# A change to a kernel

A Trainium2 kernel in Tile for eight cores. Each change is traced through the code before it is run; then its result is given, and at the end why.

## The inputs

From the reference program:

~~~python
D_MODEL = 1024
BATCH = 1
SEQ = 512
DEPTH = 2
N_MIXERS = 2
HEAD_SIZE = 64
N_HEADS = D_MODEL // HEAD_SIZE
DECAY_LORA = max(32, int(round(D_MODEL ** 0.5 * 1.8 / 32)) * 32)
AAA_LORA = max(32, int(round(D_MODEL ** 0.5 * 1.8 / 32)) * 32)
GATE_LORA = max(32, int(round(D_MODEL ** 0.8 * 0.6 / 32)) * 32)
D_FF = int(round(8 * D_MODEL / 3 / 256)) * 256
CONV_WIDTH = 31
N_RWKV = (DEPTH + 1) // 2
N_CONV = DEPTH // 2
RMS_EPS = 1e-6
LN_EPS = 1e-5
GN_EPS = 64e-5
L2_EPS = 1e-12
kernel_name = 'hybrid_rwkv7_conformer_macaron'
_first_inputs = setup_float32
_narrow_inputs = setup_float32
~~~

## The kernel

This version passes the check below. Parts that the changes do not touch are left out, as marked.

~~~python
import numpy as np
from concourse import mybir
import concourse.bass as bass
BF = mybir.dt.bfloat16
F32 = mybir.dt.float32
ACT = mybir.ActivationFunctionType
OP = mybir.AluOpType
AX = ("core_a", "core_b", "hbm")
D = 1024
KT = 8
HT = 256
NQ = 2
F_LOC = 352
FT = [(0, 128), (128, 128), (256, 96)]
CDEC = float(np.exp(-0.5))
def input_shard_spec():
    return {
        "ffn_w_gate": (None, None, None, AX),
        "ffn_w_up": (None, None, None, AX),
        "ffn_w_down": (None, None, None, AX),
        "rwkv_w_rkv": (None, None, None, AX),
        "rwkv_w0": (None, AX),
# ... lines 23 to 41 left out
        "final_norm": (AX,),
    }
def _consts():
    ident = np.eye(128, dtype=np.float32)
    s = np.arange(64)
    strict = (s[None, :] > s[:, None]).astype(np.float32)
    incl = (s[None, :] >= s[:, None]).astype(np.float32)
    m_main = np.tile(np.concatenate([strict, incl], 1), (2, 1))
    m_b = np.tile(strict, (2, 1))
    m_a = np.tile(strict.T, (2, 1))
    blk = np.kron(np.eye(2, dtype=np.float32), np.ones((64, 64), np.float32))
    return np.concatenate([ident, m_main, m_b, m_a, blk], 1)
def kernel(tc, ins, outs):
    nc = tc.nc
    from contextlib import ExitStack
    with ExitStack() as es:
        wp = es.enter_context(tc.sbuf_pool(name="w", bufs=1))
        tp = es.enter_context(tc.sbuf_pool(name="t", bufs=2))
        fp = es.enter_context(tc.sbuf_pool(name="f", bufs=2))
        up = es.enter_context(tc.sbuf_pool(name="u", bufs=1))
        pA = es.enter_context(tc.psum_pool(name="pa", bufs=5))
        pS = es.enter_context(tc.psum_pool(name="ps", bufs=3))
        _body(tc, nc, ins, outs, wp, tp, fp, up, pA, pS)
def _body(tc, nc, ins, outs, wp, tp, fp, up, pA, pS):
    V, S, G, PE = nc.vector, nc.scalar, nc.gpsimd, nc.tensor
    def wt(shape, dt, name):
        return wp.tile(shape, dt, name=name)
    def tt(shape, dt, tag):
        return tp.tile(shape, dt, tag=tag, name=tag)
    def psA(shape, dt=F32):
        return pA.tile(shape, dt, tag="A", name="pA")
    def psS(shape, dt=F32):
        return pS.tile(shape, dt, tag="S", name="pS")
    pid = nc.sync.partition_id()
    xn = up.tile([128, 4, D], BF, tag="xn", name="xn")
    for t in range(4):
        eng = nc.sync if t % 2 == 0 else nc.scalar
        eng.dma_start(out=xn[:, t, :], in_=ins["x"][0, t * 128 : (t + 1) * 128, :])
    cst_d = nc.inline_tensor(_consts(), name="consts")
    cstf = wt([128, 512], F32, "cstf")
    nc.scalar.dma_start(out=cstf[:], in_=cst_d[:, :])
    prow = wt([64, 128], BF, "prow")
    mrow = wt([56, 128], BF, "mrow")
    nc.scalar.dma_start(out=mrow[48:56, :], in_=ins["norm_gains"][0, 0, :].rearrange("(k c) -> k c", c=128))
    wg, wu, wd = {}, {}, {}
    def load_gu(l, i):
        a = fp.tile([128, KT, F_LOC], BF, tag="wg", name=f"wg{l}{i}")
        b = fp.tile([128, KT, F_LOC], BF, tag="wu", name=f"wu{l}{i}")
        ga = ins["ffn_w_gate"][l, i].rearrange("(k p) f -> p k f", p=128)
        ua = ins["ffn_w_up"][l, i].rearrange("(k p) f -> p k f", p=128)
        for k in range(0, KT, 2):
            nc.sync.dma_start(out=a[:, k : k + 2, :], in_=ga[:, k : k + 2, :])
            nc.sync.dma_start(out=b[:, k : k + 2, :], in_=ua[:, k : k + 2, :])
        wg[l, i], wu[l, i] = a, b
    def load_d(l, i):
        src = ins["ffn_w_down"][l, i].rearrange("(r f) c -> r f c", f=F_LOC)
        for f, (o, n) in enumerate(FT):
            t = fp.tile([128, 8, 128], BF, tag=f"wd{f}", name=f"wd{l}{i}{f}")
            nc.sync.dma_start(out=t[0:n], in_=src[:, o : o + n, :].rearrange("r p c -> p r c"))
            wd[l, i, f] = t
    load_gu(0, 0)
    xs = wt([128, 4, 128], BF, "xs")
    nc.sync.dma_start(
        out=xs[:],
        in_=ins["x"][0].rearrange("(t p) d -> p t d", p=128)[:, :, bass.ds(pid * 128, 128)],
    )
    prm = {}
    row = [0]
    def prow_load(name, ap, n):
        prm[name] = row[0]
        nc.sync.dma_start(out=prow[row[0] : row[0] + n, :], in_=ap)
        row[0] += n
    prow_load("ng", ins["norm_gains"].rearrange("l i d -> (l i) d")[:, bass.ds(pid * 128, 128)], 6)
    load_d(0, 0)
    nc.sync.dma_start(out=mrow[0:48, :], in_=ins["rwkv_mu"][0].rearrange("i (k c) -> (i k) c", c=128))
    for nm in ("w0", "a0", "k_k", "k_a"):
        prow_load(nm, ins["rwkv_" + nm][:, :], 1)
    prow_load("r_k", ins["rwkv_r_k"].rearrange("o h n -> o (h n)"), 1)
# ... lines 120 to 130 left out
        2,
    )
    NR = row[0]
    wrkv = wt([128, 3, KT, 128], BF, "wrkv")
    for i in range(3):
        nc.sync.dma_start(out=wrkv[:, i], in_=ins["rwkv_w_rkv"][0, i].rearrange("(k p) c -> p k c", p=128))
    wl = wt([128, KT, 96], BF, "wl")
    wl2 = wt([128, KT, 96], BF, "wl2")
    G.memset(wl[:], 0.0)
    nc.sync.dma_start(out=wl[:, :, 0:8], in_=ins["rwkv_w1"][0].rearrange("(k p) c -> p k c", p=128))
    nc.sync.dma_start(out=wl[:, :, 32:40], in_=ins["rwkv_a1"][0].rearrange("(k p) c -> p k c", p=128))
    nc.sync.dma_start(out=wl[:, :, 64:84], in_=ins["rwkv_g1"][0].rearrange("(k p) c -> p k c", p=128))
    w2t = wt([64, 128], BF, "w2t")
    a2t = wt([64, 128], BF, "a2t")
    g2t = wt([80, 2, 128], BF, "g2t")
    nc.sync.dma_start(out=w2t[:], in_=ins["rwkv_w2"][0])
    nc.sync.dma_start(out=a2t[:], in_=ins["rwkv_a2"][0])
    nc.sync.dma_start(out=g2t[:], in_=ins["rwkv_g2"][0].rearrange("(q j) c -> q j c", j=2))
    rwo = wt([128, KT, 128], BF, "rwo")
    nc.sync.dma_start(out=rwo[:], in_=ins["rwkv_w_out"][0].rearrange("(k p) c -> p k c", p=128))
    load_gu(0, 1)
    load_d(0, 1)
    load_gu(1, 0)
    load_d(1, 0)
    wci = wt([128, KT, 2, 128], BF, "wci")
    wci_src = ins["conv_w_in"][0].rearrange("(k p) (two c) -> p k two c", p=128, two=2)
    for two in range(2):
        nc.sync.dma_start(out=wci[:, :, two, :], in_=wci_src[:, :, two, bass.ds(pid * 128, 128)])
    cwo = wt([128, KT, 128], BF, "cwo")
    nc.sync.dma_start(out=cwo[:], in_=ins["conv_w_out"][0].rearrange("(k p) c -> p k c", p=128))
    load_gu(1, 1)
    load_d(1, 1)
    ident = wt([128, 128], BF, "ident")
    V.tensor_copy(ident[:], cstf[:, 0:128])
    m_main = wt([128, 128], BF, "m_main")
    m_b = wt([128, 64], BF, "m_b")
    m_a = wt([128, 64], BF, "m_a")
    blk = wt([128, 128], BF, "blk")
    blkm = wt([128, 128], BF, "blkm")
    bcol = wt([128, 2], BF, "bcol")
    ones = wt([128, 128], BF, "ones")
    V.memset(ones[:], 1.0)
    onesf = wt([128, 2], F32, "onesf")
# ... lines 174 to 179 left out
    gfull = wt([128, KT], F32, "gfull")
    def col(name, j=0):
        c = prm[name] + j
        return prmT[:, c : c + 1]
    XG = [[wt([128, KT, HT], BF, f"xg{b}{q}") for q in range(NQ)] for b in range(2)]
    HG = [[[wt([128, KT, HT], BF, f"hg{b}{q}{f}") for f in range(3)] for q in range(NQ)] for b in range(1)]
    SSG = [[wt([128, 8, 2], F32, f"ssg{b}{q}") for q in range(NQ)] for b in range(2)]
    LW = [wt([64, HT], BF, f"lw{q}") for q in range(NQ)]
    LA = [wt([64, HT], BF, f"la{q}") for q in range(NQ)]
    LG = [wt([80, 2, HT], BF, f"lg{q}") for q in range(NQ)]
    CSG = [wt([128, 8, 4], F32, f"csg{q}") for q in range(NQ)]
    FG = [wt([128, 2, 8, 128], BF, f"fg{q}") for q in range(NQ)]
# ... lines 192 to 194 left out
    NSEM = 60
    with tc.collective(replica_groups=[list(range(8))], shared_outs=shared, sems=NSEM) as cc:
        sem_i = [0]
        def send(pairs):
            sem = cc.sems[sem_i[0]]
            sem_i[0] += 1
            tot = 0
            for dst, src, pat, kw in pairs:
                tot += cc.remote_dma_broadcast_einops(dst, src, remote_sem=sem, repeat=pat, **kw)
            cc.wait_inc(sem, tot, acquire=[p[0] for p in pairs])
        AG = "R p f -> S p R f"
        def rsqrt_small(src, n, mul, eps, tag):
            a = tt([128, n], F32, tag + "a")
            V.tensor_scalar(a[:], src, mul, eps, OP.mult, OP.add)
            r = tt([128, n], F32, tag + "r")
            G.tensor_tensor(r[:], a[:], nhalf[:, 0:n], OP.pow)
            return r
        def bcast_tok(r, tag):
            dg = tt([128, HT], BF, tag + "d")
            for j in range(2):
                V.tensor_scalar(dg[:, j * 128 : (j + 1) * 128], ident[:], r[:, j : j + 1], None, OP.mult)
            p = psS([128, HT])
            PE.matmul(p[:], ones[:], dg[:], start=True, stop=True)
            o = tt([128, HT], BF, tag + "b")
            S.copy(o[:], p[:])
            return o
        def send_norm(b, q, gcol):
            xg = tt([128, HT], BF, "xgs")
            V.tensor_scalar(xg[:], xr[q][:], gcol, None, OP.mult)
            send([(XG[b][q][:], xg[:], AG, {})])
            return ss_exchange(b, q)
        def ss_exchange(b, q):
# ... lines 227 to 234 left out
            st = tt([128, 2], F32, "sst")
            V.tensor_reduce(st[:], SSG[b][q][:].rearrange("p r j -> p j r"), mybir.AxisListType.X, OP.add)
            return rsqrt_small(st[:], 2, 1.0 / D, 1e-6, "rs")
        def gu(l, i, q, xg, rb, hb):
            for f, (o, n) in enumerate(FT):
                p = psA([128, 2, HT])
                for w, m in ((wg, 0), (wu, 1)):
                    for k in range(KT):
                        PE.matmul(p[0:n, m, :], w[l, i][:, k, o : o + n], xg[:, k, :], start=(k == 0), stop=(k == KT - 1))
                s = tt([128, 2, HT], BF, "gu_s")
                V.tensor_tensor(s[0:n], p[0:n], rb[0:n].unsqueeze(1).to_broadcast([n, 2, HT]), OP.mult)
                sg = tt([128, HT], BF, "gu_g")
                S.activation(sg[0:n], s[0:n, 0, :], ACT.Silu)
                h = tt([128, HT], BF, "gu_h")
                V.tensor_tensor(h[0:n], sg[0:n], s[0:n, 1, :], OP.mult)
                dst = HG[hb][q][f]
                send([(dst[0:n], h[0:n], AG, {})])
        def dn(l, i, q, hb):
            p = psA([128, HT])
            for f, (o, n) in enumerate(FT):
                for r in range(8):
                    PE.matmul(
                        p[:],
                        wd[l, i, f][0:n, r, :],
                        HG[hb][q][f][0:n, r, :],
                        start=(f == 0 and r == 0),
                        stop=(f == 2 and r == 7),
                    )
            V.scalar_tensor_tensor(xr[q][:], p[:], 0.5, xr[q][:], OP.mult, OP.add)
        pg = psS([128, 64], BF)
        PE.transpose(pg[:, 0:56], mrow[:], ident[0:56, 0:56])
        V.tensor_copy(muT[:], pg[:, 0:56])
        V.tensor_copy(gfull[:], pg[:, 48:56])
        rb0 = []
        for q in range(NQ):
# ... lines 270 to 280 left out
                        S.activation(XG[0][q][:, kk, :], p[:, k, :], ACT.Copy, scale=gfull[:, kk : kk + 1])
            ss = tt([128, 2], F32, "ssl")
            for j in range(2):
                junk = tt([128, D], BF, "M")
                S.activation(junk[:], xn[:, 2 * q + j, :], ACT.Square, accum_out=ss[:, j : j + 1])
            r = rsqrt_small(ss[:], 2, 1.0 / D, 1e-6, "rs")
            rb0.append(bcast_tok(r, "rb"))
        for q in range(NQ):
            gu(0, 0, q, XG[0][q], rb0[q], 0)
        for q in range(NQ):
            p = psS([128, HT], BF)
            for j in range(2):
                PE.transpose(p[:, j * 128 : (j + 1) * 128], xs[:, 2 * q + j, :], ident[:])
            V.tensor_copy(xr[q][:], p[:])
        pp = psS([128, 64], BF)
        PE.transpose(pp[:, 0:NR], prow[0:NR, :], ident[0:NR, 0:NR])
        V.tensor_copy(prmT[:, 0:NR], pp[:, 0:NR])
        V.tensor_copy(m_main[:], cstf[:, 128:256])
        V.tensor_copy(m_b[:], cstf[:, 256:320])
        V.tensor_copy(m_a[:], cstf[:, 320:384])
        V.tensor_copy(blk[:], cstf[:, 384:512])
        V.tensor_scalar(blkm[:], cstf[:, 384:512], 1.0 / 64, None, OP.mult)
        V.tensor_copy(bcol[:, 0:1], cstf[:, 384:385])
        V.tensor_copy(bcol[:, 1:2], cstf[:, 448:449])
        V.memset(d0[:], 1.0)
        V.memset(d0[:, :, 0:1], 0.0)
        hw0 = wt([128, 1], F32, "hw0")
# ... lines 308 to 312 left out
        V.tensor_scalar(hbg[:], col("cb_in", 1), 0.5, None, OP.mult)
        V.tensor_scalar(oka[:], col("k_a"), -1.0, 1.0, OP.mult, OP.add)
        for q in range(NQ):
            dn(0, 0, q, 0)
            if q == 0:
                rs1 = []
            rs1.append(send_norm(1, q, col("ng", 1)))
        mu3 = muT[:, 0:48].rearrange("p (i k) -> p i k", k=KT)
        wrkv2 = up.tile([128, 3, KT, 128], BF, tag="w2", name="wrkv2")
# ... lines 322 to 324 left out
        for (c0, c1), m in (((0, 32), 1), ((32, 64), 4), ((64, 96), 5)):
# ... lines 326 to 329 left out
        HN = up.tile([128, KT, 2 + 512], BF, tag="xn", name="hn")
        V.memset(HN[:, :, 0:2], 0.0)
        st = [dict() for _ in range(NQ)]
        def rkv(q):
            d = st[q]
            rb = bcast_tok(rs1[q], "rb")
            c0 = 2 + HT * q
            for kb in range(2):
                V.tensor_tensor(
                    HN[:, kb * 4 : kb * 4 + 4, c0 : c0 + HT],
                    XG[1][q][:, kb * 4 : kb * 4 + 4, :],
                    rb[:].unsqueeze(1).to_broadcast([128, 4, HT]),
                    OP.mult,
                )
            def mix(p, wa, wb):
                for k in range(KT):
                    PE.matmul(p, wa(k), HN[:, k, c0 : c0 + HT], start=(k == 0), stop=False)
                for k in range(KT):
                    PE.matmul(p, wb(k), HN[:, k, c0 - 1 : c0 - 1 + HT], start=False, stop=(k == KT - 1))
            pl = psA([96, HT])
            mix(pl[:], lambda k: wl[:, k, :], lambda k: wl2[:, k, :])
            lt = tt([96, HT], BF, "lt")
            S.activation(lt[0:8], pl[0:8], ACT.Tanh)
            V.tensor_copy(lt[32:40], pl[32:40])
            gt = tt([96, HT], BF, "gt")
            S.activation(gt[64:84], pl[64:84], ACT.Tanh, scale=0.5)
            V.tensor_scalar(lt[64:84], gt[64:84], 0.5, 0.5, OP.mult, OP.add)
            send([
                (LW[q][:], lt[0:8], "R p f -> S (R p) f", {}),
                (LA[q][:], lt[32:40], "R p f -> S (R p) f", {}),
                (LG[q][:], lt[64:84], "R (p j) f -> S (R p) j f", {"sizes": {"j": 2}}),
            ])
            for i, nm in ((1, "k"), (0, "r"), (2, "v")):
                p = psA([128, HT])
                mix(p[:], lambda k: wrkv[:, i, k, :], lambda k: wrkv2[:, i, k, :])
                s = tt([128, HT], BF, nm + "_s")
                S.copy(s[:], p[:])
                d[nm] = s
                if nm == "k":
                    k2 = tt([128, HT], BF, "k2")
                    S.activation(k2[:], p[:], ACT.Square, scale=col("k_k"))
                    kk = tt([128, HT], BF, "kk")
                    V.tensor_scalar(kk[:], p[:], col("k_k"), None, OP.mult)
                    d["k2"], d["kk"] = k2, kk
        def expand_heads(r, tag):
            e = tt([128, 2, 2, 64], BF, tag + "e")
            V.tensor_copy(e[:], r[:].rearrange("p (j h) -> p j h", j=2).unsqueeze(3).to_broadcast([128, 2, 2, 64]))
            p = psS([128, HT])
            for j in range(2):
                PE.matmul(p[:, j * 128 : (j + 1) * 128], e[:, j], ident[:], start=True, stop=True)
            return p
        def tok_heads(sq, rhs):
            p = psS([128, 4])
            for j in range(2):
                PE.matmul(p[:, 2 * j : 2 * j + 2], sq[:, j * 128 : (j + 1) * 128], rhs, start=True, stop=True)
            return p
        def prep(q):
# ... lines 387 to 406 left out
            P = tt([128, 4, 64], BF, "P")
            Pi = tt([128, 4, 64], BF, "Pi")
            PL = tt([128, 4], F32, "PL")
# ... lines 410 to 427 left out
            AR = tt([128, 4, 2, 64], BF, "AR")
# ... lines 429 to 432 left out
            BK = tt([128, 4, 2, 64], BF, "BK")
            V.tensor_tensor(BK[:, :, 0, :], bb[:].rearrange("p (c t) -> p c t", t=64), Pi[:], OP.mult)
            V.tensor_tensor(BK[:, :, 1, :], km[:].rearrange("p (c t) -> p c t", t=64), Pi[:], OP.mult)
            BL = tt([128, 4, 128], BF, "BL")
# ... lines 437 to 447 left out
        def units():
            for c in range(4):
                for h in range(2):
                    yield c, h, 64 * h, 2 * c + h
        Sf = wt([128, 9, 64], F32, "Sf")
        Sb = wt([128, 9, 64], BF, "Sb")
        def scan(q):
            d = st[q]
            AR, BK, BL, PL = d["AR"], d["BK"], d["BL"], d["PL"]
# ... lines 457 to 462 left out
                PE.transpose(pb[:, c, :], BL[:, c, :], ident[:])
            for c, h, o, u in units():
                PE.transpose(pt[o : o + 64, c, :], AR[o : o + 64, c, 0, :], ident[o : o + 64, o : o + 64])
            X = tt([128, 4, 128], BF, "X")
            UV = tt([128, 4, 2, 64], BF, "UV")
            BH = tt([128, 4, 2, 64], BF, "BH")
            S.copy(UV[64:128].rearrange("p c h j -> p c (h j)"), pv[64:128])
            S.copy(X[:, :, 0:64], pt[:])
            V.tensor_copy(BH[:].rearrange("p c h j -> p c (h j)"), pb[:])
            M = tt([128, 2, 4, 128], BF, "M")
            for hh in range(2):
                pm = psA([128, 4, 128])
                for c, h, o, u in units():
# ... lines 476 to 485 left out
            for c, h, o, u in units():
                PE.matmul(pab[o : o + 64, 0, c, :], BK[o : o + 64, c, 0, :], AR[o : o + 64, c, 0, :], start=True, stop=True)
                PE.matmul(pab[o : o + 64, 1, c, :], AR[o : o + 64, c, 0, :], BK[o : o + 64, c, 0, :], start=True, stop=True)
            AB = tt([128, 2, 4, 64], BF, "AB")
            V.tensor_tensor(AB[:, 0], pab[:, 0], m_b[:].unsqueeze(1).to_broadcast([128, 4, 64]), OP.mult)
            V.tensor_tensor(AB[:, 1], pab[:, 1], m_a[:].unsqueeze(1).to_broadcast([128, 4, 64]), OP.mult)
            pv = psA([128, 4, 64])
            for c, h, o, u in units():
                PE.matmul(pv[o : o + 64, c, :], M[64:128, h, c, 0:64], UV[64:128, c, h, :], start=True, stop=True)
            S.copy(X[:, :, 64:128], pv[:])
            W = tt([64, 2, 4, 64], BF, "W")
            for lv in range(6):
                last = lv == 5
                if not last:
                    px = psA([128, 4, 128])
                    for c, h, o, u in units():
                        PE.matmul(px[o : o + 64, c, :], AB[o : o + 64, 0, c, :], X[o : o + 64, c, :], start=True, stop=True)
                    pn = psA([128, 2, 4, 64])
                    for c, h, o, u in units():
                        PE.matmul(pn[o : o + 64, 0, c, :], AB[o : o + 64, 1, c, :], AB[o : o + 64, 0, c, :], start=True, stop=True)
                        if lv < 4:
                            PE.matmul(pn[o : o + 64, 1, c, :], AB[o : o + 64, 0, c, :], AB[o : o + 64, 1, c, :], start=True, stop=True)
                    ABn = tt([128, 2, 4, 64], BF, "AB")
                    if lv < 4:
                        S.copy(ABn[:], pn[:])
                    else:
                        S.copy(ABn[:, 0], pn[:, 0])
                    Xn = tt([128, 4, 128], BF, "X")
                    V.tensor_tensor(Xn[:], px[:], X[:], OP.add)
                    X, AB = Xn, ABn
                else:
# ... lines 517 to 524 left out
            pG = psA([128, 4, 64])
            for c, h, o, u in units():
                PE.matmul(pG[o : o + 64, c, :], W[:, h, c, :], BH[0:64, c, h, :], start=True, stop=True)
            GT = tt([128, 4, 64], BF, "GT")
            S.copy(GT[:], pG[:])
            pQ = psA([128, 4, 64])
            for c, h, o, u in units():
                PE.matmul(pQ[o : o + 64, c, :], W[:, h, c, :], M[0:64, h, c, 64:128], start=True, stop=True)
            Q = tt([128, 4, 64], BF, "Q")
            V.tensor_tensor(Q[:], pQ[:], AR[:, :, 1, :], OP.add)
            for c in range(4):
                g = 4 * q + c
# ... lines 537 to 570 left out
            yg = tt([128, HT], BF, "yg")
            V.tensor_tensor(yg[:], yn[:], d["g"][:], OP.mult)
            send([(XG[0][q][:], yg[:], AG, {})])
        rkv(0)
        rkv(1)
        prep(0)
        prep(1)
        rs2 = []
        for q in range(NQ):
            scan(q)
        for q in range(NQ):
            p = psA([128, HT])
            for k in range(KT):
                PE.matmul(p[:], rwo[:, k, :], XG[0][q][:, k, :], start=(k == 0), stop=(k == KT - 1))
            V.tensor_tensor(xr[q][:], xr[q][:], p[:], OP.add)
            rs2.append(send_norm(1, q, col("ng", 2)))
        def ffn(l, i, xb, rs, hb, nxt):
            rbs = [bcast_tok(rs[q], "rb") for q in range(NQ)]
            for q in range(NQ):
                gu(l, i, q, XG[xb][q], rbs[q], hb)
            out = []
            for q in range(NQ):
                dn(l, i, q, hb)
                out.append(nxt(q))
            return out
        dgs = up.tile([128, 31, 128], BF, tag="w2", name="dgs")
        for j in range(31):
            G.tensor_scalar(dgs[:, j, :], ident[:], col("cdw", j), None, OP.mult)
        rs3 = ffn(0, 1, 1, rs2, 0, lambda q: send_norm(0, q, col("ng", 3)))
        rs4 = ffn(1, 0, 0, rs3, 0, lambda q: send_norm(1, q, col("ng", 4)))
        HC = wt([128, 32 + 512], BF, "hc")
        V.memset(HC[:, 0:32], 0.0)
        def conv_in(q):
            rb = bcast_tok(rs4[q], "rb")
            p = psA([128, 2, HT])
            for m in range(2):
                for k in range(KT):
                    PE.matmul(p[:, m, :], wci[:, k, m, :], XG[1][q][:, k, :], start=(k == 0), stop=(k == KT - 1))
            s = tt([128, 2, HT], BF, "gu_s")
            V.tensor_tensor(s[:], p[:], rb[:].unsqueeze(1).to_broadcast([128, 2, HT]), OP.mult)
            th = tt([128, HT], BF, "gu_g")
            S.activation(th[:], s[:, 1, :], ACT.Tanh, bias=hbg[:], scale=0.5)
            gt = tt([128, HT], BF, "gu_h")
            V.tensor_scalar(gt[:], th[:], 0.5, 0.5, OP.mult, OP.add)
            V.scalar_tensor_tensor(
                HC[:, 32 + HT * q : 32 + HT * (q + 1)], s[:, 0, :], col("cb_in", 0), gt[:], OP.add, OP.mult
            )
        def conv_dw(q):
            p = psA([128, HT])
            for j in range(31):
                o = 2 + j + HT * q
                PE.matmul(p[:], dgs[:, j, :], HC[:, o : o + HT], start=(j == 0), stop=(j == 30))
            y = tt([128, HT], F32, "th")
            S.activation(y[:], p[:], ACT.Identity, bias=col("cdw_b"))
            y2 = tt([128, HT], F32, "lw")
            S.activation(y2[:], y[:], ACT.Square)
            pst = psS([128, 4])
            for j in range(2):
                PE.matmul(pst[:, j : j + 1], y[:, j * 128 : (j + 1) * 128], onesf[:, 0:1], start=True, stop=True)
                PE.matmul(pst[:, 2 + j : 3 + j], y2[:, j * 128 : (j + 1) * 128], onesf[:, 0:1], start=True, stop=True)
            cs = tt([128, 4], F32, "cs")
            V.tensor_copy(cs[:], pst[:])
            send([(CSG[q][:], cs[:], AG, {})])
            ct = tt([128, 4], F32, "ct")
            V.tensor_reduce(ct[:], CSG[q][:].rearrange("p r j -> p j r"), mybir.AxisListType.X, OP.add)
            mv = tt([128, 4], F32, "mv")
            V.tensor_scalar(mv[:], ct[:], 1.0 / D, None, OP.mult)
            m2 = tt([128, 2], F32, "m2")
            V.tensor_tensor(m2[:], mv[:, 0:2], mv[:, 0:2], OP.mult)
            vv = tt([128, 2], F32, "vv")
            V.tensor_tensor(vv[:], mv[:, 2:4], m2[:], OP.subtract)
            V.tensor_scalar(vv[:], vv[:], 0.0, 1e-5, OP.max, OP.add)
            rr = tt([128, 4], F32, "rr")
            G.tensor_tensor(rr[:, 0:2], vv[:], nhalf[:, 0:2], OP.pow)
            V.scalar_tensor_tensor(rr[:, 2:4], mv[:, 0:2], -1.0, rr[:, 0:2], OP.mult, OP.mult)
            dg = tt([128, 4, 128], BF, "X")
            for j in range(4):
                V.tensor_scalar(dg[:, j, :], ident[:], rr[:, j : j + 1], None, OP.mult)
            pb = psS([128, 4, 128])
            PE.matmul(pb[:].rearrange("p a b -> p (a b)"), ones[:], dg[:].rearrange("p a b -> p (a b)"), start=True, stop=True)
            z = tt([128, HT], F32, "cl")
            V.tensor_tensor(z[:], y[:], pb[:, 0:2, :].rearrange("p a b -> p (a b)"), OP.mult)
            V.tensor_tensor(z[:], z[:], pb[:, 2:4, :].rearrange("p a b -> p (a b)"), OP.add)
            sl = tt([128, HT], BF, "yn")
            S.activation(sl[:], z[:], ACT.Silu, bias=col("cln_b"), scale=col("cln_g"))
            send([(XG[0][q][:], sl[:], AG, {})])
        def conv_out(q):
            p = psA([128, HT])
            for k in range(KT):
                PE.matmul(p[:], cwo[:, k, :], XG[0][q][:, k, :], start=(k == 0), stop=(k == KT - 1))
            V.scalar_tensor_tensor(xr[q][:], p[:], col("cb_out"), xr[q][:], OP.add, OP.add)
            return send_norm(1, q, col("ng", 5))
        conv_in(0)
        conv_in(1)
        conv_dw(0)
        conv_dw(1)
        rs5 = [conv_out(0), conv_out(1)]
        def final(q):
            xf = tt([128, HT], BF, "xgs")
            V.tensor_scalar(xf[:], xr[q][:], col("fin"), None, OP.mult)
            r = ss_exchange(0, q)
            p = psS([128, 2, 128], BF)
            for j in range(2):
                PE.transpose(p[:, j, :], xf[:, j * 128 : (j + 1) * 128], ident[:])
            fo = tt([128, 2, 128], BF, "fo")
            V.tensor_scalar(fo[:, 0, :], p[:, 0, :], r[:, 0:1], None, OP.mult)
            S.activation(fo[:, 1, :], p[:, 1, :], ACT.Copy, scale=r[:, 1:2])
            send([(FG[q][:], fo[:], "R p j c -> S p j R c", {})])
            nc.sync.dma_start(
                out=outs[0][0, q * HT : (q + 1) * HT, :].rearrange("(j p) d -> p j d", p=128),
                in_=FG[q][:].rearrange("p j r c -> p j (r c)"),
            )
        ffn(1, 1, 1, rs5, 0, final)
~~~

## The check

Each version is built for the chip and then run in the instruction-level simulator with its race detector on. The run must end, and the outputs must be finite and agree with the reference within bounds. A version can fail by a data race, a semaphore race, a deadlock, NaN or inf, wrong values, a read of memory that it has not written, or a refusal by the build. The simulator fills memory that was never written with NaN and refuses most reads of bytes that still belong to an earlier tile. Tile gives a tile its slot at its first write; tiles of one tag take their slots in the order in which the code first writes them, while other ready work may be reordered; a deadlock over slots is found when the kernel is built.

## Change 1, to the kernel above

~~~diff
--- before.py
+++ after.py
@@ -42,7 +42,6 @@
         "final_norm": (AX,),
     }
 def _consts():
-    ident = np.eye(128, dtype=np.float32)
     s = np.arange(64)
     strict = (s[None, :] > s[:, None]).astype(np.float32)
     incl = (s[None, :] >= s[:, None]).astype(np.float32)
@@ -50,61 +49,90 @@
     m_b = np.tile(strict, (2, 1))
     m_a = np.tile(strict.T, (2, 1))
     blk = np.kron(np.eye(2, dtype=np.float32), np.ones((64, 64), np.float32))
-    return np.concatenate([ident, m_main, m_b, m_a, blk], 1)
+    return np.concatenate([m_main, m_b, m_a, blk], 1)
 def kernel(tc, ins, outs):
     nc = tc.nc
     from contextlib import ExitStack
     with ExitStack() as es:
         wp = es.enter_context(tc.sbuf_pool(name="w", bufs=1))
         tp = es.enter_context(tc.sbuf_pool(name="t", bufs=2))
+        qp = es.enter_context(tc.sbuf_pool(name="q", bufs=1))
         fp = es.enter_context(tc.sbuf_pool(name="f", bufs=2))
         up = es.enter_context(tc.sbuf_pool(name="u", bufs=1))
-        pA = es.enter_context(tc.psum_pool(name="pa", bufs=5))
-        pS = es.enter_context(tc.psum_pool(name="ps", bufs=3))
-        _body(tc, nc, ins, outs, wp, tp, fp, up, pA, pS)
-def _body(tc, nc, ins, outs, wp, tp, fp, up, pA, pS):
+        pA = es.enter_context(tc.psum_pool(name="pa", bufs=4))
+        pS = es.enter_context(tc.psum_pool(name="ps", bufs=4))
+        _body(tc, nc, ins, outs, wp, tp, qp, fp, up, pA, pS)
+def _body(tc, nc, ins, outs, wp, tp, qp, fp, up, pA, pS):
     V, S, G, PE = nc.vector, nc.scalar, nc.gpsimd, nc.tensor
     def wt(shape, dt, name):
         return wp.tile(shape, dt, name=name)
     def tt(shape, dt, tag):
         return tp.tile(shape, dt, tag=tag, name=tag)
+    def t1(shape, dt, tag):
+        return qp.tile(shape, dt, tag=tag, name=tag)
     def psA(shape, dt=F32):
         return pA.tile(shape, dt, tag="A", name="pA")
     def psS(shape, dt=F32):
         return pS.tile(shape, dt, tag="S", name="pS")
     pid = nc.sync.partition_id()
+    ident = wt([128, 128], BF, "ident")
+    G.memset(ident[:], 0.0)
+    G.affine_select(
+        out=ident[:], in_=ident[:], compare_op=OP.not_equal, fill=1.0, base=0, pattern=[[-1, 128]], channel_multiplier=1
+    )
     xn = up.tile([128, 4, D], BF, tag="xn", name="xn")
-    for t in range(4):
-        eng = nc.sync if t % 2 == 0 else nc.scalar
-        eng.dma_start(out=xn[:, t, :], in_=ins["x"][0, t * 128 : (t + 1) * 128, :])
-    cst_d = nc.inline_tensor(_consts(), name="consts")
-    cstf = wt([128, 512], F32, "cstf")
-    nc.scalar.dma_start(out=cstf[:], in_=cst_d[:, :])
-    prow = wt([64, 128], BF, "prow")
-    mrow = wt([56, 128], BF, "mrow")
-    nc.scalar.dma_start(out=mrow[48:56, :], in_=ins["norm_gains"][0, 0, :].rearrange("(k c) -> k c", c=128))
     wg, wu, wd = {}, {}, {}
-    def load_gu(l, i):
+    bg = []
+    def back(ins_, lag=2):
+        if len(bg) >= lag:
+            tc.add_manual_dep(
+                ins_.ins,
+                bg[-lag].ins.name,
+                mybir.DependencyInfo(mybir.DependencyClass.Sync, mybir.DependencyReason.DATA),
+                reason="background loads run two at a time",
+            )
+        bg.append(ins_)
+    def now(ins_):
+        pass
+    def load_gu(l, i, how, step=4):
         a = fp.tile([128, KT, F_LOC], BF, tag="wg", name=f"wg{l}{i}")
         b = fp.tile([128, KT, F_LOC], BF, tag="wu", name=f"wu{l}{i}")
         ga = ins["ffn_w_gate"][l, i].rearrange("(k p) f -> p k f", p=128)
         ua = ins["ffn_w_up"][l, i].rearrange("(k p) f -> p k f", p=128)
-        for k in range(0, KT, 2):
-            nc.sync.dma_start(out=a[:, k : k + 2, :], in_=ga[:, k : k + 2, :])
-            nc.sync.dma_start(out=b[:, k : k + 2, :], in_=ua[:, k : k + 2, :])
+        for k in range(0, KT, step):
+            how(nc.sync.dma_start(out=a[:, k : k + step, :], in_=ga[:, k : k + step, :]))
+            how(nc.sync.dma_start(out=b[:, k : k + step, :], in_=ua[:, k : k + step, :]))
         wg[l, i], wu[l, i] = a, b
-    def load_d(l, i):
+    def load_d(l, i, how):
         src = ins["ffn_w_down"][l, i].rearrange("(r f) c -> r f c", f=F_LOC)
-        for f, (o, n) in enumerate(FT):
-            t = fp.tile([128, 8, 128], BF, tag=f"wd{f}", name=f"wd{l}{i}{f}")
-            nc.sync.dma_start(out=t[0:n], in_=src[:, o : o + n, :].rearrange("r p c -> p r c"))
-            wd[l, i, f] = t
-    load_gu(0, 0)
+        t = fp.tile([128, 8, 2, 128], BF, tag="wda", name=f"wda{l}{i}")
+        for h in range(2):
+            how(
+                nc.sync.dma_start(
+                    out=t[:, 4 * h : 4 * h + 4].rearrange("p r j c -> p r (j c)"),
+                    in_=src[4 * h : 4 * h + 4, 0:256, :].rearrange("r (p j) c -> p r (j c)", j=2),
+                )
+            )
+        t2 = fp.tile([96, 8, 128], BF, tag="wdb", name=f"wdb{l}{i}")
+        how(nc.sync.dma_start(out=t2[:], in_=src[:, 256:352, :].rearrange("r p c -> p r c")))
+        wd[l, i] = (t, t2)
+    for t in range(2):
+        nc.sync.dma_start(out=xn[:, t, :], in_=ins["x"][0, t * 128 : (t + 1) * 128, :])
+    load_gu(0, 0, now, 2)
+    mrow = wt([56, 128], BF, "mrow")
+    nc.scalar.dma_start(out=mrow[48:56, :], in_=ins["norm_gains"][0, 0, :].rearrange("(k c) -> k c", c=128))
+    nc.scalar.dma_start(out=mrow[0:48, :], in_=ins["rwkv_mu"][0].rearrange("i (k c) -> (i k) c", c=128))
+    for t in range(2, 4):
+        nc.sync.dma_start(out=xn[:, t, :], in_=ins["x"][0, t * 128 : (t + 1) * 128, :])
+    load_d(0, 0, now)
     xs = wt([128, 4, 128], BF, "xs")
-    nc.sync.dma_start(
-        out=xs[:],
-        in_=ins["x"][0].rearrange("(t p) d -> p t d", p=128)[:, :, bass.ds(pid * 128, 128)],
+    back(
+        nc.sync.dma_start(
+            out=xs[:],
+            in_=ins["x"][0].rearrange("(t p) d -> p t d", p=128)[:, :, bass.ds(pid * 128, 128)],
+        )
     )
+    prow = wt([64, 128], BF, "prow")
     prm = {}
     row = [0]
     def prow_load(name, ap, n):
@@ -112,8 +140,6 @@
         nc.sync.dma_start(out=prow[row[0] : row[0] + n, :], in_=ap)
         row[0] += n
     prow_load("ng", ins["norm_gains"].rearrange("l i d -> (l i) d")[:, bass.ds(pid * 128, 128)], 6)
-    load_d(0, 0)
-    nc.sync.dma_start(out=mrow[0:48, :], in_=ins["rwkv_mu"][0].rearrange("i (k c) -> (i k) c", c=128))
     for nm in ("w0", "a0", "k_k", "k_a"):
         prow_load(nm, ins["rwkv_" + nm][:, :], 1)
     prow_load("r_k", ins["rwkv_r_k"].rearrange("o h n -> o (h n)"), 1)
@@ -131,37 +157,38 @@
         2,
     )
     NR = row[0]
-    wrkv = wt([128, 3, KT, 128], BF, "wrkv")
-    for i in range(3):
-        nc.sync.dma_start(out=wrkv[:, i], in_=ins["rwkv_w_rkv"][0, i].rearrange("(k p) c -> p k c", p=128))
     wl = wt([128, KT, 96], BF, "wl")
     wl2 = wt([128, KT, 96], BF, "wl2")
     G.memset(wl[:], 0.0)
-    nc.sync.dma_start(out=wl[:, :, 0:8], in_=ins["rwkv_w1"][0].rearrange("(k p) c -> p k c", p=128))
-    nc.sync.dma_start(out=wl[:, :, 32:40], in_=ins["rwkv_a1"][0].rearrange("(k p) c -> p k c", p=128))
-    nc.sync.dma_start(out=wl[:, :, 64:84], in_=ins["rwkv_g1"][0].rearrange("(k p) c -> p k c", p=128))
+    back(nc.sync.dma_start(out=wl[:, :, 0:8], in_=ins["rwkv_w1"][0].rearrange("(k p) c -> p k c", p=128)))
+    back(nc.sync.dma_start(out=wl[:, :, 32:40], in_=ins["rwkv_a1"][0].rearrange("(k p) c -> p k c", p=128)))
+    back(nc.sync.dma_start(out=wl[:, :, 64:84], in_=ins["rwkv_g1"][0].rearrange("(k p) c -> p k c", p=128)))
+    wrkv = wt([128, 3, KT, 128], BF, "wrkv")
+    for i in (1, 0, 2):
+        back(nc.sync.dma_start(out=wrkv[:, i], in_=ins["rwkv_w_rkv"][0, i].rearrange("(k p) c -> p k c", p=128)))
+    cst_d = nc.inline_tensor(_consts(), name="consts")
+    cstf = wt([128, 384], F32, "cstf")
+    back(nc.sync.dma_start(out=cstf[:], in_=cst_d[:, :]))
     w2t = wt([64, 128], BF, "w2t")
     a2t = wt([64, 128], BF, "a2t")
     g2t = wt([80, 2, 128], BF, "g2t")
-    nc.sync.dma_start(out=w2t[:], in_=ins["rwkv_w2"][0])
-    nc.sync.dma_start(out=a2t[:], in_=ins["rwkv_a2"][0])
-    nc.sync.dma_start(out=g2t[:], in_=ins["rwkv_g2"][0].rearrange("(q j) c -> q j c", j=2))
+    back(nc.sync.dma_start(out=w2t[:], in_=ins["rwkv_w2"][0]))
+    back(nc.sync.dma_start(out=a2t[:], in_=ins["rwkv_a2"][0]))
+    back(nc.sync.dma_start(out=g2t[:], in_=ins["rwkv_g2"][0].rearrange("(q j) c -> q j c", j=2)))
     rwo = wt([128, KT, 128], BF, "rwo")
-    nc.sync.dma_start(out=rwo[:], in_=ins["rwkv_w_out"][0].rearrange("(k p) c -> p k c", p=128))
-    load_gu(0, 1)
-    load_d(0, 1)
-    load_gu(1, 0)
-    load_d(1, 0)
-    wci = wt([128, KT, 2, 128], BF, "wci")
-    wci_src = ins["conv_w_in"][0].rearrange("(k p) (two c) -> p k two c", p=128, two=2)
-    for two in range(2):
-        nc.sync.dma_start(out=wci[:, :, two, :], in_=wci_src[:, :, two, bass.ds(pid * 128, 128)])
-    cwo = wt([128, KT, 128], BF, "cwo")
-    nc.sync.dma_start(out=cwo[:], in_=ins["conv_w_out"][0].rearrange("(k p) c -> p k c", p=128))
-    load_gu(1, 1)
-    load_d(1, 1)
-    ident = wt([128, 128], BF, "ident")
-    V.tensor_copy(ident[:], cstf[:, 0:128])
+    back(nc.sync.dma_start(out=rwo[:], in_=ins["rwkv_w_out"][0].rearrange("(k p) c -> p k c", p=128)))
+    load_gu(0, 1, back)
+    load_d(0, 1, back)
+    def load_late():
+        load_gu(1, 0, back)
+        load_d(1, 0, back)
+        wci = wt([128, KT, 2, 128], BF, "wci")
+        wci_src = ins["conv_w_in"][0].rearrange("(k p) (two c) -> p k two c", p=128, two=2)
+        for two in range(2):
+            back(nc.sync.dma_start(out=wci[:, :, two, :], in_=wci_src[:, :, two, bass.ds(pid * 128, 128)]))
+        cwo = wt([128, KT, 128], BF, "cwo")
+        back(nc.sync.dma_start(out=cwo[:], in_=ins["conv_w_out"][0].rearrange("(k p) c -> p k c", p=128)))
+        return wci, cwo
     m_main = wt([128, 128], BF, "m_main")
     m_b = wt([128, 64], BF, "m_b")
     m_a = wt([128, 64], BF, "m_a")
@@ -235,32 +262,57 @@
             st = tt([128, 2], F32, "sst")
             V.tensor_reduce(st[:], SSG[b][q][:].rearrange("p r j -> p j r"), mybir.AxisListType.X, OP.add)
             return rsqrt_small(st[:], 2, 1.0 / D, 1e-6, "rs")
-        def gu(l, i, q, xg, rb, hb):
+        FCOL = (slice(0, 256, 2), slice(1, 256, 2), slice(256, 352))
+        def gu_tail(q, f, n, p, rb):
+            s = tt([128, 2, HT], BF, "gu_s")
+            V.tensor_tensor(s[0:n], p[0:n], rb[0:n].unsqueeze(1).to_broadcast([n, 2, HT]), OP.mult)
+            sg = tt([128, HT], BF, "gu_g")
+            S.activation(sg[0:n], s[0:n, 0, :], ACT.Silu)
+            h = tt([128, HT], BF, "gu_h")
+            V.tensor_tensor(h[0:n], sg[0:n], s[0:n, 1, :], OP.mult)
+            send([(HG[0][q][f][0:n], h[0:n], AG, {})])
+        def gu(l, i, q, xg, rb, k_outer=False):
+            ws = (wg[l, i], wu[l, i])
+            if k_outer:
+                ps = [psA([128, 2, HT]) for _ in FT]
+                for k in range(KT):
+                    for m in range(2):
+                        for f, (o, n) in enumerate(FT):
+                            PE.matmul(
+                                ps[f][0:n, m, :],
+                                ws[m][:, k, FCOL[f]],
+                                xg[:, k, :],
+                                start=(k == 0 and m == 0),
+                                stop=(k == KT - 1),
+                                skip_group_check=True,
+                            )
+                for f, (o, n) in enumerate(FT):
+                    gu_tail(q, f, n, ps[f], rb)
+                return
             for f, (o, n) in enumerate(FT):
                 p = psA([128, 2, HT])
-                for w, m in ((wg, 0), (wu, 1)):
+                for m in range(2):
                     for k in range(KT):
-                        PE.matmul(p[0:n, m, :], w[l, i][:, k, o : o + n], xg[:, k, :], start=(k == 0), stop=(k == KT - 1))
-                s = tt([128, 2, HT], BF, "gu_s")
-                V.tensor_tensor(s[0:n], p[0:n], rb[0:n].unsqueeze(1).to_broadcast([n, 2, HT]), OP.mult)
-                sg = tt([128, HT], BF, "gu_g")
-                S.activation(sg[0:n], s[0:n, 0, :], ACT.Silu)
-                h = tt([128, HT], BF, "gu_h")
-                V.tensor_tensor(h[0:n], sg[0:n], s[0:n, 1, :], OP.mult)
-                dst = HG[hb][q][f]
-                send([(dst[0:n], h[0:n], AG, {})])
-        def dn(l, i, q, hb):
+                        PE.matmul(p[0:n, m, :], ws[m][:, k, FCOL[f]], xg[:, k, :], start=(k == 0), stop=(k == KT - 1))
+                gu_tail(q, f, n, p, rb)
+        def dn(l, i, q):
             p = psA([128, HT])
+            da, db = wd[l, i]
             for f, (o, n) in enumerate(FT):
                 for r in range(8):
                     PE.matmul(
                         p[:],
-                        wd[l, i, f][0:n, r, :],
-                        HG[hb][q][f][0:n, r, :],
+                        da[:, r, f, :] if f < 2 else db[:, r, :],
+                        HG[0][q][f][0:n, r, :],
                         start=(f == 0 and r == 0),
                         stop=(f == 2 and r == 7),
                     )
             V.scalar_tensor_tensor(xr[q][:], p[:], 0.5, xr[q][:], OP.mult, OP.add)
+        warm = psS([128, 128])
+        for _ in range(28):
+            PE.matmul(warm[:], ident[:], ident[:], start=True, stop=True)
+        dum = wt([128, 1], F32, "dum")
+        S.activation(dum[:], onesf[:, 0:1], ACT.Silu)
         pg = psS([128, 64], BF)
         PE.transpose(pg[:, 0:56], mrow[:], ident[0:56, 0:56])
         V.tensor_copy(muT[:], pg[:, 0:56])
@@ -281,12 +333,11 @@
                         S.activation(XG[0][q][:, kk, :], p[:, k, :], ACT.Copy, scale=gfull[:, kk : kk + 1])
             ss = tt([128, 2], F32, "ssl")
             for j in range(2):
-                junk = tt([128, D], BF, "M")
+                junk = t1([128, D], BF, "M%d" % q)
                 S.activation(junk[:], xn[:, 2 * q + j, :], ACT.Square, accum_out=ss[:, j : j + 1])
             r = rsqrt_small(ss[:], 2, 1.0 / D, 1e-6, "rs")
             rb0.append(bcast_tok(r, "rb"))
-        for q in range(NQ):
-            gu(0, 0, q, XG[0][q], rb0[q], 0)
+            gu(0, 0, q, XG[0][q], rb0[q], k_outer=(q == 0))
         for q in range(NQ):
             p = psS([128, HT], BF)
             for j in range(2):
@@ -295,13 +346,13 @@
         pp = psS([128, 64], BF)
         PE.transpose(pp[:, 0:NR], prow[0:NR, :], ident[0:NR, 0:NR])
         V.tensor_copy(prmT[:, 0:NR], pp[:, 0:NR])
-        V.tensor_copy(m_main[:], cstf[:, 128:256])
-        V.tensor_copy(m_b[:], cstf[:, 256:320])
-        V.tensor_copy(m_a[:], cstf[:, 320:384])
-        V.tensor_copy(blk[:], cstf[:, 384:512])
-        V.tensor_scalar(blkm[:], cstf[:, 384:512], 1.0 / 64, None, OP.mult)
-        V.tensor_copy(bcol[:, 0:1], cstf[:, 384:385])
-        V.tensor_copy(bcol[:, 1:2], cstf[:, 448:449])
+        V.tensor_copy(m_main[:], cstf[:, 0:128])
+        V.tensor_copy(m_b[:], cstf[:, 128:192])
+        V.tensor_copy(m_a[:], cstf[:, 192:256])
+        V.tensor_copy(blk[:], cstf[:, 256:384])
+        V.tensor_scalar(blkm[:], cstf[:, 256:384], 1.0 / 64, None, OP.mult)
+        V.tensor_copy(bcol[:, 0:1], cstf[:, 256:257])
+        V.tensor_copy(bcol[:, 1:2], cstf[:, 320:321])
         V.memset(d0[:], 1.0)
         V.memset(d0[:, :, 0:1], 0.0)
         hw0 = wt([128, 1], F32, "hw0")
@@ -313,7 +364,7 @@
         V.tensor_scalar(hbg[:], col("cb_in", 1), 0.5, None, OP.mult)
         V.tensor_scalar(oka[:], col("k_a"), -1.0, 1.0, OP.mult, OP.add)
         for q in range(NQ):
-            dn(0, 0, q, 0)
+            dn(0, 0, q)
             if q == 0:
                 rs1 = []
             rs1.append(send_norm(1, q, col("ng", 1)))
@@ -330,8 +381,12 @@
         HN = up.tile([128, KT, 2 + 512], BF, tag="xn", name="hn")
         V.memset(HN[:, :, 0:2], 0.0)
         st = [dict() for _ in range(NQ)]
-        def rkv(q):
-            d = st[q]
+        def mix(p, wa, wb, c0):
+            for k in range(KT):
+                PE.matmul(p, wa(k), HN[:, k, c0 : c0 + HT], start=(k == 0), stop=False)
+            for k in range(KT):
+                PE.matmul(p, wb(k), HN[:, k, c0 - 1 : c0 - 1 + HT], start=False, stop=(k == KT - 1))
+        def lora(q):
             rb = bcast_tok(rs1[q], "rb")
             c0 = 2 + HT * q
             for kb in range(2):
@@ -341,13 +396,8 @@
                     rb[:].unsqueeze(1).to_broadcast([128, 4, HT]),
                     OP.mult,
                 )
-            def mix(p, wa, wb):
-                for k in range(KT):
-                    PE.matmul(p, wa(k), HN[:, k, c0 : c0 + HT], start=(k == 0), stop=False)
-                for k in range(KT):
-                    PE.matmul(p, wb(k), HN[:, k, c0 - 1 : c0 - 1 + HT], start=False, stop=(k == KT - 1))
             pl = psA([96, HT])
-            mix(pl[:], lambda k: wl[:, k, :], lambda k: wl2[:, k, :])
+            mix(pl[:], lambda k: wl[:, k, :], lambda k: wl2[:, k, :], c0)
             lt = tt([96, HT], BF, "lt")
             S.activation(lt[0:8], pl[0:8], ACT.Tanh)
             V.tensor_copy(lt[32:40], pl[32:40])
@@ -359,9 +409,12 @@
                 (LA[q][:], lt[32:40], "R p f -> S (R p) f", {}),
                 (LG[q][:], lt[64:84], "R (p j) f -> S (R p) j f", {"sizes": {"j": 2}}),
             ])
+        def rkv(q):
+            d = st[q]
+            c0 = 2 + HT * q
             for i, nm in ((1, "k"), (0, "r"), (2, "v")):
                 p = psA([128, HT])
-                mix(p[:], lambda k: wrkv[:, i, k, :], lambda k: wrkv2[:, i, k, :])
+                mix(p[:], lambda k: wrkv[:, i, k, :], lambda k: wrkv2[:, i, k, :], c0)
                 s = tt([128, HT], BF, nm + "_s")
                 S.copy(s[:], p[:])
                 d[nm] = s
@@ -463,13 +516,13 @@
                 PE.transpose(pb[:, c, :], BL[:, c, :], ident[:])
             for c, h, o, u in units():
                 PE.transpose(pt[o : o + 64, c, :], AR[o : o + 64, c, 0, :], ident[o : o + 64, o : o + 64])
-            X = tt([128, 4, 128], BF, "X")
-            UV = tt([128, 4, 2, 64], BF, "UV")
-            BH = tt([128, 4, 2, 64], BF, "BH")
+            X = tt([128, 4, 128], BF, "X%d" % q)
+            UV = t1([128, 4, 2, 64], BF, "UV%d" % q)
+            BH = t1([128, 4, 2, 64], BF, "BH%d" % q)
             S.copy(UV[64:128].rearrange("p c h j -> p c (h j)"), pv[64:128])
             S.copy(X[:, :, 0:64], pt[:])
             V.tensor_copy(BH[:].rearrange("p c h j -> p c (h j)"), pb[:])
-            M = tt([128, 2, 4, 128], BF, "M")
+            M = t1([128, 2, 4, 128], BF, "M%d" % q)
             for hh in range(2):
                 pm = psA([128, 4, 128])
                 for c, h, o, u in units():
@@ -486,31 +539,31 @@
             for c, h, o, u in units():
                 PE.matmul(pab[o : o + 64, 0, c, :], BK[o : o + 64, c, 0, :], AR[o : o + 64, c, 0, :], start=True, stop=True)
                 PE.matmul(pab[o : o + 64, 1, c, :], AR[o : o + 64, c, 0, :], BK[o : o + 64, c, 0, :], start=True, stop=True)
-            AB = tt([128, 2, 4, 64], BF, "AB")
+            AB = tt([128, 2, 4, 64], BF, "AB%d" % q)
             V.tensor_tensor(AB[:, 0], pab[:, 0], m_b[:].unsqueeze(1).to_broadcast([128, 4, 64]), OP.mult)
             V.tensor_tensor(AB[:, 1], pab[:, 1], m_a[:].unsqueeze(1).to_broadcast([128, 4, 64]), OP.mult)
             pv = psA([128, 4, 64])
             for c, h, o, u in units():
                 PE.matmul(pv[o : o + 64, c, :], M[64:128, h, c, 0:64], UV[64:128, c, h, :], start=True, stop=True)
             S.copy(X[:, :, 64:128], pv[:])
-            W = tt([64, 2, 4, 64], BF, "W")
+            W = t1([64, 2, 4, 64], BF, "W%d" % q)
             for lv in range(6):
                 last = lv == 5
                 if not last:
                     px = psA([128, 4, 128])
                     for c, h, o, u in units():
                         PE.matmul(px[o : o + 64, c, :], AB[o : o + 64, 0, c, :], X[o : o + 64, c, :], start=True, stop=True)
-                    pn = psA([128, 2, 4, 64])
+                    pn = psS([128, 2, 4, 64])
                     for c, h, o, u in units():
                         PE.matmul(pn[o : o + 64, 0, c, :], AB[o : o + 64, 1, c, :], AB[o : o + 64, 0, c, :], start=True, stop=True)
                         if lv < 4:
                             PE.matmul(pn[o : o + 64, 1, c, :], AB[o : o + 64, 0, c, :], AB[o : o + 64, 1, c, :], start=True, stop=True)
-                    ABn = tt([128, 2, 4, 64], BF, "AB")
+                    ABn = tt([128, 2, 4, 64], BF, "AB%d" % q)
                     if lv < 4:
                         S.copy(ABn[:], pn[:])
                     else:
                         S.copy(ABn[:, 0], pn[:, 0])
-                    Xn = tt([128, 4, 128], BF, "X")
+                    Xn = tt([128, 4, 128], BF, "X%d" % q)
                     V.tensor_tensor(Xn[:], px[:], X[:], OP.add)
                     X, AB = Xn, ABn
                 else:
@@ -525,12 +578,12 @@
             pG = psA([128, 4, 64])
             for c, h, o, u in units():
                 PE.matmul(pG[o : o + 64, c, :], W[:, h, c, :], BH[0:64, c, h, :], start=True, stop=True)
-            GT = tt([128, 4, 64], BF, "GT")
+            GT = t1([128, 4, 64], BF, "GT%d" % q)
             S.copy(GT[:], pG[:])
             pQ = psA([128, 4, 64])
             for c, h, o, u in units():
                 PE.matmul(pQ[o : o + 64, c, :], W[:, h, c, :], M[0:64, h, c, 64:128], start=True, stop=True)
-            Q = tt([128, 4, 64], BF, "Q")
+            Q = t1([128, 4, 64], BF, "Q%d" % q)
             V.tensor_tensor(Q[:], pQ[:], AR[:, :, 1, :], OP.add)
             for c in range(4):
                 g = 4 * q + c
@@ -571,33 +624,41 @@
             yg = tt([128, HT], BF, "yg")
             V.tensor_tensor(yg[:], yn[:], d["g"][:], OP.mult)
             send([(XG[0][q][:], yg[:], AG, {})])
-        rkv(0)
-        rkv(1)
-        prep(0)
-        prep(1)
         rs2 = []
-        for q in range(NQ):
-            scan(q)
-        for q in range(NQ):
+        def rwkv_out(q):
             p = psA([128, HT])
             for k in range(KT):
                 PE.matmul(p[:], rwo[:, k, :], XG[0][q][:, k, :], start=(k == 0), stop=(k == KT - 1))
             V.tensor_tensor(xr[q][:], xr[q][:], p[:], OP.add)
             rs2.append(send_norm(1, q, col("ng", 2)))
-        def ffn(l, i, xb, rs, hb, nxt):
+        lora(0)
+        lora(1)
+        rkv(0)
+        prep(0)
+        scan(0)
+        rkv(1)
+        prep(1)
+        S.activation(dum[:], st[1]["PL"][:, 0:1], ACT.Silu)
+        rwkv_out(0)
+        scan(1)
+        rwkv_out(1)
+        wci, cwo = load_late()
+        def ffn(l, i, xb, rs, nxt):
             rbs = [bcast_tok(rs[q], "rb") for q in range(NQ)]
             for q in range(NQ):
-                gu(l, i, q, XG[xb][q], rbs[q], hb)
+                gu(l, i, q, XG[xb][q], rbs[q])
             out = []
             for q in range(NQ):
-                dn(l, i, q, hb)
+                dn(l, i, q)
                 out.append(nxt(q))
             return out
         dgs = up.tile([128, 31, 128], BF, tag="w2", name="dgs")
         for j in range(31):
-            G.tensor_scalar(dgs[:, j, :], ident[:], col("cdw", j), None, OP.mult)
-        rs3 = ffn(0, 1, 1, rs2, 0, lambda q: send_norm(0, q, col("ng", 3)))
-        rs4 = ffn(1, 0, 0, rs3, 0, lambda q: send_norm(1, q, col("ng", 4)))
+            V.tensor_scalar(dgs[:, j, :], ident[:], col("cdw", j), None, OP.mult)
+        rs3 = ffn(0, 1, 1, rs2, lambda q: send_norm(0, q, col("ng", 3)))
+        rs4 = ffn(1, 0, 0, rs3, lambda q: send_norm(1, q, col("ng", 4)))
+        load_gu(1, 1, back)
+        load_d(1, 1, back)
         HC = wt([128, 32 + 512], BF, "hc")
         V.memset(HC[:, 0:32], 0.0)
         def conv_in(q):
@@ -631,6 +692,9 @@
             cs = tt([128, 4], F32, "cs")
             V.tensor_copy(cs[:], pst[:])
             send([(CSG[q][:], cs[:], AG, {})])
+            st[q]["cy"] = y
+        def conv_norm(q):
+            y = st[q]["cy"]
             ct = tt([128, 4], F32, "ct")
             V.tensor_reduce(ct[:], CSG[q][:].rearrange("p r j -> p j r"), mybir.AxisListType.X, OP.add)
             mv = tt([128, 4], F32, "mv")
@@ -643,7 +707,7 @@
             rr = tt([128, 4], F32, "rr")
             G.tensor_tensor(rr[:, 0:2], vv[:], nhalf[:, 0:2], OP.pow)
             V.scalar_tensor_tensor(rr[:, 2:4], mv[:, 0:2], -1.0, rr[:, 0:2], OP.mult, OP.mult)
-            dg = tt([128, 4, 128], BF, "X")
+            dg = tt([128, 4, 128], BF, "X%d" % q)
             for j in range(4):
                 V.tensor_scalar(dg[:, j, :], ident[:], rr[:, j : j + 1], None, OP.mult)
             pb = psS([128, 4, 128])
@@ -664,7 +728,10 @@
         conv_in(1)
         conv_dw(0)
         conv_dw(1)
-        rs5 = [conv_out(0), conv_out(1)]
+        conv_norm(0)
+        rs5 = [conv_out(0)]
+        conv_norm(1)
+        rs5.append(conv_out(1))
         def final(q):
             xf = tt([128, HT], BF, "xgs")
             V.tensor_scalar(xf[:], xr[q][:], col("fin"), None, OP.mult)
@@ -680,4 +747,4 @@
                 out=outs[0][0, q * HT : (q + 1) * HT, :].rearrange("(j p) d -> p j d", p=128),
                 in_=FG[q][:].rearrange("p j r c -> p j (r c)"),
             )
-        ffn(1, 1, 1, rs5, 0, final)
+        ffn(1, 1, 1, rs5, final)
~~~

### Trace

1. Hunks in order.
- `_consts` loses the identity; `cstf` becomes [128, 384].
- Pool `qp` (bufs=1) with `t1` is added; PSUM goes from 5+3 to 4+4 banks.
- `ident` is made on GpSimd.
- `back` adds a dependency two loads back; `load_gu` takes a step; `load_d` uses `wda` [128,8,2,128] and `wdb` [96,8,128].
- Loads are reordered; `load_late` and `load_gu(1,1)` move later.
- `gu` takes interleaved columns `FCOL` and a `k_outer` form; `dn` matches; `warm` and `dum` are added.
- Mask offsets drop by 128.
- `rkv` splits into `lora` and `rkv`; scan tags become per q; `pn` moves to `psS`.
- The RWKV and conv phases are reordered; `dgs` moves to VectorE.

2. Constants. The widths are m_main 128, m_b 64, m_a 64, blk 128, total 384. The reads are 0:128, 128:192, 192:256 and 256:384. `bcol` reads 256 and 320, the first columns of the two blocks of `blk`, formerly 384 and 448. All agree.

3. Identity. The memset puts 0 everywhere. The affine value is p − j; `not_equal` keeps 0 where p ≠ j and fills 1.0 where p = j. Both instructions are on GpSimd, each core working its own partitions, and the operand is in SBUF. The tile framework tracks the in-place write and the later PE reads, so `warm` reads written bytes. `onesf`, read by `dum`, has its fill in lines left out, ahead of this point.

4. Do weight columns and down-projection rows still pair? For f=0, output partition p is column 2p (0, 2, …, 254); for f=1 it is 2p+1; for f=2 it is 256+p. `"r (p j) c -> p r (j c)"` with j=2 puts row 2p+j at `t[p, r, j, :]`. `da[:, r, f, :]` is therefore row 2p+f, and `db[:, r, :]` is row 256+p over 96 partitions. Halves h=0,1 fill r 0–3 and 4–7. `HG` holds the same permutation from every rank, so the sum is over matching indices. The step-2 stationary read stays inside the row: its last index is 255 of 352.

5. Does `k_outer` lose a partial sum? Each `ps[f]` is 2×256×4 = 2048 bytes, one bank, and three banks of four are held. Only k=0, m=0 has `start`. The Trainium skill's PSUM page says such a matmul clears the written bits of the whole bank on the quadrants it writes, and that a later one without the flag overwrites where the bit is clear. So m=1, k=0 overwrites, k=1 to 7 accumulate, and k=7 is the last for each m. Had m=1 also started, m=0's k=0 sum would have been lost; the condition `k == 0 and m == 0` prevents it. For f=2, n=96 covers three whole quadrants. The same tile gets two column ranges on one engine, and the m=0 matmul stands first in code order with its gate load issued before the up load. The ordinary form finishes m=0 before m=1 starts; clearing touches bits, not data.

6. PSUM slots. `gu_tail` needs `rb`, whose `psS` tile was written and read earlier, so the three A banks do not wait on an A bank. In the doubling levels, `px` is on A and `pn` on S; `pn` is drained by `S.copy` and `px` by the add, so neither needs a later tile. `warm` is written 28 times and never read; it releases after its last matmul. Scan's other PSUM tiles are partly left out, so their count is not judged.

7. Could the load chain close a cycle? All background loads issue on `nc.sync`, each waiting on the load two before. `load_gu(1,0)` takes the slot of `wg00`, freed after `gu(0,0)`; `load_d(1,0)` that of `wda00`, freed after `dn(0,0)`. Both stand after `rwkv_out(1)`. `load_gu(1,1)` and `load_d(1,1)` need the 01 slots, freed in `ffn(0,1)`, and stand after `ffn(1,0)`. Every wait points back to work that needs no later load. `wci, cwo = load_late()` binds both names before `conv_in` or `conv_out` is called.

8. Single-buffer tags. `M0` holds junk j=0, then j=1, both written on ScalarE, then scan's `M`; each earlier tile is finished before the next first write. `UV`, `BH`, `W`, `GT` and `Q` each have one tile per q. `X%d` and `AB%d` alternate two slots: level 1 writes `Xn` into the slot whose tile was last read at level 0. `conv_norm` reuses `X%d` long afterwards. `y` tiles under `th` are two live in two slots. Space: `X` gains 2 KiB and `AB` 2 KiB, `cstf` gives back 512 bytes, and the other new tags replace equal ones; growth is small.

9. Do remote writes now overtake a peer's reads? `rwkv_out(0)` sends into `XG[1][0]` and `SSG[1][0]` before `scan(1)`. It first needs `XG[0][0]`, the `yg` of all ranks; each peer's `yg` for q=0 comes from its `rkv(0)`, which reads `HN` made from its `XG[1][0]` and `rs1[0]`. So the peers' reads are over.

10. The conv counterpart: `conv_out(0)` overwrites `XG[1][0]` after receiving every `sl` for q=0, which follows each peer's `conv_dw(0)`, hence its `conv_in(0)` reading that buffer. `HG[0][q]` in the next feed-forward is resent after receiving every rank's norm for q, sent after that rank's `dn`. The `yg` send into `XG[0][q]` follows `dn(0,0,q)`, which needed every peer's `gu(0,0,q)`. The chains hold per q.

11. RWKV order. `mix` for q=1 reads column c0−1 = 257, written by `lora(0)`; q=0 reads column 1, zeroed by the memset. `lora` sets `LW`, `LA` and `LG` before either `prep`. `rs1[0]` and `rs1[1]` are both used before `rwkv_out(0)` makes another `rsr`. `st[1]["PL"]` is read after `prep(1)`; scan's own read of `d["PL"]` shows that key exists. `dgs` reuses the `w2` slot after `rkv(1)`, and VectorE may write SBUF. The send count is the same, so `NSEM` = 60 still covers it.

12. Forecast: no fault follows from the printed lines. The riskiest new access is the `k_outer` write of m=1 into a bank whose bits only m=0 clears, closed by `start=(k == 0 and m == 0)` ahead of it in PE order. What remains is the unseen PSUM use in scan under four A banks and the builder's handling of the manual dependency. A pass is expected.

Verdict before the run: it passes the check (chance of passing: 77 in 100).

### Result

The version passed the check.

## Why change 1 passed

A near version was refused by the build:

~~~text
ValueError: Not enough space for pool "u" with 15.78125 kb per partition, max_allocated=0 in MemoryType.SB. There was 12.75 kb per partition left
Pool allocated at kernel.py:68
~~~

From that version to this one:

~~~diff
--- before.py
+++ after.py
@@ -57,10 +57,11 @@
         wp = es.enter_context(tc.sbuf_pool(name="w", bufs=1))
         tp = es.enter_context(tc.sbuf_pool(name="t", bufs=2))
+        qp = es.enter_context(tc.sbuf_pool(name="q", bufs=1))
         fp = es.enter_context(tc.sbuf_pool(name="f", bufs=2))
         up = es.enter_context(tc.sbuf_pool(name="u", bufs=1))
         pA = es.enter_context(tc.psum_pool(name="pa", bufs=4))
         pS = es.enter_context(tc.psum_pool(name="ps", bufs=4))
-        _body(tc, nc, ins, outs, wp, tp, fp, up, pA, pS)
-def _body(tc, nc, ins, outs, wp, tp, fp, up, pA, pS):
+        _body(tc, nc, ins, outs, wp, tp, qp, fp, up, pA, pS)
+def _body(tc, nc, ins, outs, wp, tp, qp, fp, up, pA, pS):
     V, S, G, PE = nc.vector, nc.scalar, nc.gpsimd, nc.tensor
     def wt(shape, dt, name):
@@ -68,4 +69,6 @@
     def tt(shape, dt, tag):
         return tp.tile(shape, dt, tag=tag, name=tag)
+    def t1(shape, dt, tag):
+        return qp.tile(shape, dt, tag=tag, name=tag)
     def psA(shape, dt=F32):
         return pA.tile(shape, dt, tag="A", name="pA")
@@ -331,5 +334,5 @@
             ss = tt([128, 2], F32, "ssl")
             for j in range(2):
-                junk = tt([128, D], BF, "M%d" % q)
+                junk = t1([128, D], BF, "M%d" % q)
                 S.activation(junk[:], xn[:, 2 * q + j, :], ACT.Square, accum_out=ss[:, j : j + 1])
             r = rsqrt_small(ss[:], 2, 1.0 / D, 1e-6, "rs")
@@ -515,10 +518,10 @@
                 PE.transpose(pt[o : o + 64, c, :], AR[o : o + 64, c, 0, :], ident[o : o + 64, o : o + 64])
             X = tt([128, 4, 128], BF, "X%d" % q)
-            UV = tt([128, 4, 2, 64], BF, "UV%d" % q)
-            BH = tt([128, 4, 2, 64], BF, "BH%d" % q)
+            UV = t1([128, 4, 2, 64], BF, "UV%d" % q)
+            BH = t1([128, 4, 2, 64], BF, "BH%d" % q)
             S.copy(UV[64:128].rearrange("p c h j -> p c (h j)"), pv[64:128])
             S.copy(X[:, :, 0:64], pt[:])
             V.tensor_copy(BH[:].rearrange("p c h j -> p c (h j)"), pb[:])
-            M = tt([128, 2, 4, 128], BF, "M%d" % q)
+            M = t1([128, 2, 4, 128], BF, "M%d" % q)
             for hh in range(2):
                 pm = psA([128, 4, 128])
@@ -544,5 +547,5 @@
                 PE.matmul(pv[o : o + 64, c, :], M[64:128, h, c, 0:64], UV[64:128, c, h, :], start=True, stop=True)
             S.copy(X[:, :, 64:128], pv[:])
-            W = tt([64, 2, 4, 64], BF, "W%d" % q)
+            W = t1([64, 2, 4, 64], BF, "W%d" % q)
             for lv in range(6):
                 last = lv == 5
@@ -576,10 +579,10 @@
             for c, h, o, u in units():
                 PE.matmul(pG[o : o + 64, c, :], W[:, h, c, :], BH[0:64, c, h, :], start=True, stop=True)
-            GT = tt([128, 4, 64], BF, "GT%d" % q)
+            GT = t1([128, 4, 64], BF, "GT%d" % q)
             S.copy(GT[:], pG[:])
             pQ = psA([128, 4, 64])
             for c, h, o, u in units():
                 PE.matmul(pQ[o : o + 64, c, :], W[:, h, c, :], M[0:64, h, c, 64:128], start=True, stop=True)
-            Q = tt([128, 4, 64], BF, "Q%d" % q)
+            Q = t1([128, 4, 64], BF, "Q%d" % q)
             V.tensor_tensor(Q[:], pQ[:], AR[:, :, 1, :], OP.add)
             for c in range(4):
~~~

The place most easily broken is SBUF space. Scan's tags were split by q, and a split tag in `tp` (bufs=2) gets two slots per q. Per partition `M` is 2048 bytes, `UV`, `BH` and `W` 1024 each, `GT` and `Q` 512 each: 6144 bytes. Two q with two slots make 24 KiB; the unsplit tags took 12 KiB.

The near version did that with `junk = tt([128, D], BF, "M%d" % q)` and the other `tt` lines. Its message says pool "u" wanted 15.78125 kb and 12.75 were left, 3.03125 short. Pool u is `hn` at 8224 bytes plus `dgs` at 7936, exactly 15.78125 KiB.

Here `qp = es.enter_context(tc.sbuf_pool(name="q", bufs=1))` with `t1` holds the same twelve tags once: 12 KiB, 12 KiB less. About 24.75 KiB is left before u. Only `X` and `AB` stay doubled, adding 2 KiB each.

One slot suffices because scan runs once per q; the two junk tiles of `M0` or `M1` are finished before that scan's `M`. The rule, a pool reserving `bufs` slots for each tag, comes from the framework; the limit comes from the message.

The trace in hindsight. The forecast was right. Step 8 decided it: "the other new tags replace equal ones" recounts as 12 KiB before and 12 KiB after, with `X` and `AB` adding 4 KiB. Step 12 ranked the `k_outer` bank as riskiest; the near version's run points to space instead.

Step 7 is false in "each waiting on the load two before": `if len(bg) >= lag` leaves the first two `back` loads, `xs` and the first `wl` load, without a dependency. No cycle follows.

Step 3 rested on left-out lines for `onesf`, as step 6 did for scan's PSUM. Step 5 leaned on load order for the m=0 matmul being first. The run settles these, the four A banks and the manual dependency for the build and simulator; nothing here was run on a chip.

To carry over. When tags are split per half to let two phases overlap, multiply each new tag by its pool's `bufs` and compare the sum with the old one; a tag written once per half may need only a single slot, after checking every earlier tile that shares it.
